# A change to a kernel

A Trainium2 kernel in Tile. Each change is traced through the code before it is run; then its result is given, and at the end why.

## The inputs

From the reference program:

~~~python
D_MODEL = 1024
BATCH = 1
SEQ = 512
DEPTH = 2
GRID_W = 64
CTX_LEN = 256
N_MIXERS = 3
N_RET = len(range(0, DEPTH, N_MIXERS))
N_HG = len(range(1, DEPTH, N_MIXERS))
N_M2 = len(range(2, DEPTH, N_MIXERS))
NORM_EPS = 1e-6
RET_HEADS = 4
RET_DK = D_MODEL // RET_HEADS
RET_DV = 2 * RET_DK
RET_PROJ = 2 * RET_HEADS * RET_DK + 2 * RET_HEADS * RET_DV
RET_CHUNK = 64
ROPE_BASE = 10000.0
HG_DK = 128
HG_HEADS = D_MODEL // HG_DK
HG_PROJ = 5 * D_MODEL
HG_CHUNK = 32
M2_DINNER = 2 * D_MODEL
M2_HEADDIM = 64
M2_HEADS = M2_DINNER // M2_HEADDIM
M2_GROUPS = 4
M2_HPG = M2_HEADS // M2_GROUPS
M2_DSTATE = 128
M2_CONV_DIM = M2_DINNER + 2 * M2_GROUPS * M2_DSTATE
M2_PROJ = M2_DINNER + M2_CONV_DIM + 2 * M2_HEADS
M2_CONV_W = 3
M2_CHUNK = 64
FFN_HIDDEN = 2816
FFN_CONV_W = 3
kernel_name = 'hybrid_ret_hgrn2_ssd_prefix_dit'
~~~

The reference program's inputs, by name, type and shape:

~~~text
x: float32 [1, 512, 1024]
c: float32 [1, 1024]
ctx: float32 [1, 256, 1024]
c_ctx: float32 [1024]
ada_w: float32 [2, 1024, 6144]
ada_b: float32 [2, 6144]
norm_g: float32 [2, 4, 1024]
ret_w_in: float32 [1, 1024, 6144]
ret_w_out: float32 [1, 2048, 1024]
ret_decay: float32 [1, 2, 4]
ret_gn: float32 [1, 2048]
hg_w_in: float32 [1, 1024, 5120]
hg_w_out: float32 [1, 1024, 1024]
hg_lb: float32 [2, 1024]
hg_gn: float32 [1, 1024]
m2_w_in: float32 [0, 1024, 5184]
m2_w_out: float32 [0, 2048, 1024]
m2_conv_w: float32 [0, 3, 3072]
m2_conv_b: float32 [0, 3072]
m2_dt_bias: float32 [0, 2, 32]
m2_a_log: float32 [0, 2, 32]
m2_d: float32 [0, 32]
m2_gn: float32 [0, 2048]
ffn_w_up: float32 [2, 1024, 5632]
ffn_conv_w: float32 [2, 3, 2816]
ffn_conv_b: float32 [2, 2816]
ffn_w_down: float32 [2, 2816, 1024]
~~~

## The kernel

This version passes the check below. Parts that the changes do not touch are left out, as marked.

~~~python
from collections import deque
from contextlib import ExitStack
import numpy as np
import concourse.bass as bass
import concourse.tile as tile
from concourse import mybir
F32 = mybir.dt.float32
F32R = mybir.dt.float32r
U8 = mybir.dt.uint8
AF = mybir.ActivationFunctionType
ALU = mybir.AluOpType
P = 128
D = 1024
NF = 8
TL = 512
TC = 256
T = TL + TC
W = 256
EPS = 1e-6
FT = 22
TINY = 1e-37
LAT = slice(0, TL)
CTX = slice(TL, T)
# ... lines 24 to 29 stand in the diff
        pool = lambda name, **kw: es.enter_context(tc.tile_pool(name=name, bufs=1, **kw))
        self.cp = pool("const")
        self.wp = pool("weights")
        self.up = pool("acts")
        self.dp = pool("scratch", space=bass.MemoryType.DRAM)
        self.pm = pool("psum", space=bass.MemoryType.PSUM)
    def acc(self, name, n=512):
        return self.pm.tile([P, 512], F32, tag="mm", name=name, bufs=6)[:, :n]
    def sml(self, name, n=512):
        return self.pm.tile([P, 512], F32, tag="sc", name=name, bufs=2)[:, :n]
    def const(self, name, dt=F32, pool=None, eng=None):
        ap = self.t[name]
        tl = (pool or self.cp).tile(list(ap.shape), dt, name="c_" + name)
        (eng or self.nc.scalar).dma_start(tl, ap)
        return tl
    def split(self, hi, lo, raw, eng=None):
        self.nc.scalar.activation(hi, raw, AF.Copy)
        (eng or self.nc.vector).tensor_tensor(lo, raw, hi.bitcast(F32), ALU.subtract)
    def wraw(self, srcs, kn, n, name):
        raw = self.wp.tile([P, kn, n], F32, tag="raw", name="r" + name, bufs=2)
        o = 0
        for s in srcs:
            self.nc.sync.dma_start(raw[:, :, o : o + s.shape[2]], s)
            o += s.shape[2]
        return raw
    def weights(self, srcs, kn, n, name, eng=None):
        raw = self.wraw(srcs if isinstance(srcs, list) else [srcs], kn, n, name)
        hi = self.wp.tile([P, kn, n], F32R, tag="hi", name="h" + name, bufs=2)
        lo = self.wp.tile([P, kn, n], F32R, tag="lo", name="l" + name, bufs=2)
        step = 1 if n == 512 else 2
        for k in range(0, kn, step):
            ks = slice(k, k + step)
            self.split(hi[:, ks], lo[:, ks], raw[:, ks], eng)
        return hi, lo
    def mm3g(self, outs, ks):
        nc = self.nc
        n = 3 * len(ks)
        for o, s in outs:
            i = 0
            for lh, ll, rh, rl in ks:
                for a, b in ((lh, rh), (lh, rl), (ll, rh)):
                    nc.tensor.matmul(o, a, b[:, s], start=(i == 0), stop=(i == n - 1))
                    i += 1
                yield 3 * o.shape[1]
    def mm3(self, outs, ks):
        for _ in self.mm3g(outs, ks):
            pass
# ... lines 77 to 85 stand in the diff
        return r
    def setup(self):
        nc, cp = self.nc, self.cp
        cT = self.const("cT", eng=nc.sync)
        self.fold, self.ada_b, self.norm_g, self.sel = (self.const(c) for c in ("fold", "ada_b", "norm_g", "sel"))
        self.rsel, self.ident = self.const("rsel"), self.const("ident")
        self.ones = cp.tile([P, P], F32, name="ones")
        nc.vector.memset(self.ones, 1.0)
        self.sc = cp.tile([P, NF, 32], F32, name="sc")
        nc.vector.memset(self.sc, 0.0)
        nc.scalar.activation(self.sc[:, :, 0:2], cT, AF.Silu)
        nc.vector.tensor_scalar(self.norm_g, self.norm_g, -0.5 / D, None, ALU.mult)
        self.mod = [cp.tile([P, 6, NF, 2], F32, name=f"mod{i}") for i in range(2)]
        self.rows = cp.tile([P, 2, 256], F32, name="rows")
        self.eps = cp.tile([P, 1], F32, name="eps")
        nc.vector.memset(self.eps, EPS)
        self.mv = {}
        self.gains = {k: self.dp.tile([2, D], F32, name=f"gain{k[0]}{k[1]}") for k in ((0, 2), (0, 5), (1, 2), (1, 5))}
        self.fill, self.acc_due, self.fin_due = deque(), None, None
    def small_params(self, tmp):
        nc, cp = self.nc, self.cp
        dec = self.const("ret_decay", eng=nc.sync)
        mk = lambda nm: cp.tile([P, 8], F32, name="lg_" + nm)
        x = tmp("lgs")
        nx, e, z, z2, s, w = (x[:, 8 * j : 8 * j + 8] for j in range(6))
        self.ret_lg, self.ret_nlg = mk("lg"), mk("nlg")
# ... lines 112 to 116 left out
        nc.vector.tensor_tensor(w, nx, w, ALU.subtract)
        nc.vector.scalar_tensor_tensor(e, w, 1.0, e, ALU.add, ALU.mult)
        nc.vector.tensor_scalar(w, e, 2.0, None, ALU.add)
# ... lines 120 to 134 left out
        mk = lambda nm: cp.tile([P, NF], F32, name="lb_" + nm)
# ... lines 136 to 147 left out
    def ada_mm(self, nm, raw, c):
        nc = self.nc
        rows = self.rows[:, c % 2]
        ps = self.sml("ada" + nm, 256)
# ... lines 152 to 164 left out
    def ada_now(self, i, s, c, big):
        nm = f"{i}_{s}_{c}"
        raw = big([P, NF, 256], F32, "rada" + nm)
# ... lines 168 to 170 left out
        rows = self.ada_mm(nm, raw, c)
# ... lines 172 to 178 left out
    def ada(self, i, s, spread=False):
        nc = self.nc
        scr = self.dp.tile([1 if spread else 4, 2, D], F32, name=f"ascr{i}_{s}")
        rows = self.rows
        load = lambda c: self.wraw([self.ada_src(i, s, c)], NF, 256, f"ada{i}_{s}_{c}")
        def part(c):
            rw = self.ada_mm(f"{i}_{s}_{c}", load(c), c)
            for v in range(2):
                nc.scalar.dma_start(scr[:, v, c * 256 : c * 256 + 256], rw[v:P:32, :])
# ... lines 188 to 235 left out
        ps = self.sml(f"adag{i}_{s}", P)[0:16]
# ... lines 237 to 246 left out
    def filler(self, n):
        for _ in range(n):
            if self.fill:
                self.fill.popleft()()
            elif self.acc_due:
                self.acc_due()
                self.acc_due = None
            elif self.fin_due:
                self.fin_due()
                self.fin_due = None
# ... lines 257 to 267 left out
        return self.up.tile(shape, dt, tag="u", name=name, bufs=4)
    def new_u(self, name):
        return [self.ubuf([P, 4, T], F32R, f"u{name}{j}") for j in range(4)]
    def uhl(self, u, k, s=ALL):
        return u[k // 4][:, k % 4, s], u[2 + k // 4][:, k % 4, s]
    def norm_in(self, nm, chunk, hsrc, mods, u, big, tmp, late):
        nc = self.nc
        t0, v = chunk
        cs = slice(t0, t0 + W)
        pair = lambda x, p: x[:, 2 * p : 2 * p + 2]
        hx = big([P, NF + 4, W], F32, "hc" + nm)
        yield "new"
        hc, sums = hx[:, :NF], hx[:, NF:]
        nc.sync.dma_start(hc, hsrc.rearrange("(f p) t -> p f t", p=P)[:, :, cs])
        yield "dma"
        for p in range(4):
            q = pair(sums, p // 2) if p % 2 == 0 else tmp(f"qh{p}{nm}").rearrange("p (a t) -> p a t", a=2)
            nc.scalar.activation(q, pair(hc, p), AF.Square)
            if p % 2:
                nc.vector.tensor_tensor(pair(sums, p // 2), pair(sums, p // 2), q, ALU.add)
        yield "sq_h"
        ps = self.sml(f"npsh{nm}", W)
        nc.vector.tensor_tensor(pair(sums, 0), pair(sums, 0), pair(sums, 1), ALU.add)
        self.colsum(ps, [sums[:, j] for j in range(2)])
        r = tmp(f"rh{nm}")
        rb = self.rstd(r[:, :W], r[:, W:], ps, D).unsqueeze(1).broadcast_to([P, 2, W])
        yield "norm_h"
        for p in range(4):
            (nc.gpsimd if p > 1 else nc.vector).tensor_tensor(pair(hc, p), pair(hc, p), rb, ALU.mult)
        yield "unit"
        A = mods()
        for p in range(4):
            uu = [pair(u[j + p // 2][:, :, cs], p % 2) for j in (0, 2)]
            for f in range(2):
                x, a = hc[:, 2 * p + f], A[:, 2 * p + f, v : v + 1]
                nc.scalar.activation(uu[0][:, f], x, AF.Copy, scale=a)
                nc.vector.scalar_tensor_tensor(uu[1][:, f], x, a, uu[0][:, f].bitcast(F32), ALU.mult, ALU.subtract)
            yield f"u{p}"
        for p in range(4):
            self.modulate(pair(hc, p), pair(A, p), pair(late(), p), v)
            self.split(*(pair(u[j + p // 2][:, :, cs], p % 2) for j in (0, 2)), pair(hc, p))
        yield "late"
    def handover(self, nm, y, hsrc, gain, mods, u, hdst, nb, big, tmp):
        nc = self.nc
        per = y[0].shape[1]
        hx = [big([P, 3, D], F32, f"hx{nm}{j}") for j in range((nb + 2) // 3)]
        if nb % 3:
# ... lines 315 to 365 stand in the diff
            for x in g:
                if x == label:
                    break
    def modulate(self, x, A, B, v):
        for f in range(2):
            self.nc.gpsimd.tensor_scalar(x[:, f], x[:, f], A[:, f, v : v + 1], B[:, f, v : v + 1], ALU.mult, ALU.add)
    def evac(self, y, b, c, ps, first):
        per = y[0].shape[1]
        dst = y[b // per][:, b % per, c * 512 : c * 512 + 512]
        if first:
            self.nc.scalar.activation(dst, ps, AF.Copy)
# ... lines 377 to 442 stand in the diff
        wi = self.t["ret_w_in"].rearrange("(k p) n -> p k n", p=P)
        A = [self.ada_now(0, 1, c, big) for c in range(4)]
        B = [self.ada_now(0, 0, c, big) for c in range(4)]
        h = [self.norm_in(f"in{ci}", ch, self.t["hT"], lambda: self.modvec(0, "A1"), u, big, tmp,
                          lambda: self.mod[0][:, 0]) for ci, ch in enumerate(BOTH)]
        def go(*gs):
            for g in gs:
                next(g, None)
        ws = [None, None]
        def lw(z):
            raw = self.wraw([wi[:, :, 1024 * z : 1024 * z + 256]], NF, 256, f"rl{z}")
            hi = self.wp.tile([P, NF, 256], F32R, tag="hi", name=f"hrl{z}", bufs=2)
            lo = self.wp.tile([P, NF, 256], F32R, tag="lo", name=f"lrl{z}", bufs=2)
            ws[z] = (hi, lo)
            yield
            for k in range(0, NF, 2):
                ks = slice(k, k + 2)
                self.split(hi[:, ks], lo[:, ks], raw[:, ks], None if z == 0 and k > 2 else nc.gpsimd)
                yield
        w0, w1 = lw(0), lw(1)
        to, (h0, h1, h2) = self.to, h
        go(*A)
        for g in h:
            to(g, "new")
        go(*B)
        with self.tc.manual_schedule(engines={mybir.EngineType.Activation}):
            go(A[0], A[0], A[1])
            to(h0, "dma")
            go(A[1], A[0])
            to(h0, "sq_h")
            go(A[1])
            to(h0, "norm_h", "unit")
            go(A[2], A[2], A[3], w0, A[3], A[2])
# ... lines 476 to 487 left out
        bs = self.mod[0][:, 0]
        bx = tmp("bx", 256).rearrange("p (k m) -> p k m", m=32)
        wb = [self.cp.tile([P, 2, 2], F32, name=f"wb{z}") for z in range(2)]
        def wbias(z):
            ps = self.sml(f"wb{z}", 256)
            for n, w in enumerate(ws[z]):
# ... lines 494 to 497 left out
            rows = self.rows[:, z]
            nc.scalar.activation(rows, ps, AF.Copy)
            yield
            pt = self.sml(f"wbt{z}", 4)
            for m in range(2):
                nc.tensor.matmul(pt[:, 2 * m : 2 * m + 2], rows[:, m * P : m * P + P], self.fold, start=True, stop=True)
# ... lines 504 to 506 left out
            yield
        wbs = [wbias(z) for z in range(2)]
        def split_b():
            nc.vector.memset(bx, 0.0)
            nc.vector.tensor_copy(bx[:, :, 0:2], bs)
        def each(ps):
            for j in range(4):
                epi(j, ps[j], wb[j // 2][:, j % 2])
        hooks = {
            (0, 1): lambda: to(h1, "norm_h", "unit"),
            (0, 2): lambda: (to(h1, "u3"), to(h2, "norm_h", "unit"), go(B[0])),
            (0, 3): lambda: (go(B[1], B[0]), extra()),
            (1, 0): lambda: (go(B[2], B[1]), to(h2, "u3")),
            (1, 1): lambda: go(B[3], B[2]),
            (1, 2): lambda: (go(B[3]), split_b(), to(h0, "late")),
            (1, 3): lambda: go(wbs[0]),
# ... lines 523 to 529 stand in the diff
        nc, t, tc = self.nc, self.t, self.tc
        wi = t["ret_w_in"].rearrange("(k p) n -> p k n", p=P)
        wo = t["ret_w_out"].rearrange("(k p) n -> p k n", p=P)
        es = ExitStack()
        rp = es.enter_context(tc.tile_pool(name="ret", bufs=1))
        big = lambda s, dt, n: rp.tile(s, dt, tag="b", name=n, bufs=7)
        tmp = lambda n, w=TL, dt=F32: rp.tile([P, TL], dt, tag="t", name=n, bufs=7)[:, :w]
        ogd = [self.dp.tile([P, 4, T], F32, name=f"ogd{h}") for h in range(3)]
        def strips(h):
            T1 = rp.tile([P, 896], F32, tag="T1", name=f"T1_{h}")
            T2 = rp.tile([P, 640], F32, tag="T2", name=f"T2_{h}")
            gf, ngb = self.ret_lg[:, h : h + 1], self.ret_nlg[:, 4 + h : 5 + h]
            def piece(dst, base, g, mask):
                w = dst.shape[1]
                nc.gpsimd.iota(dst, [[1, w]], base=base, channel_multiplier=-1, allow_small_or_imprecise_dtypes=True)
                nc.scalar.activation(dst, dst, AF.Exp, scale=g)
                if mask:
                    nc.gpsimd.affine_select(dst, dst, [[mask, w]], ALU.is_ge, 0.0, base=mask * base,
                                            channel_multiplier=-mask)
            for dst, n, bf, bb, m in ((T1, 448, -384, -384, 1), (T2, 320, 128, -640, 0)):
                for o in range(0, dst.shape[1], n):
                    s = slice(o, o + n)
                    tb = tmp(f"tb{h}{n}{o}", n)
                    piece(dst[:, s], o + bf, gf, m)
                    piece(tb, o + bb, ngb, -m)
                    nc.gpsimd.tensor_tensor(dst[:, s], dst[:, s], tb, ALU.add)
            return T1, T2
        def proj(col0, ncols, name, epi):
            for c in range(0, ncols, 256):
                wh, wl = self.weights(wi[:, :, col0 + c : col0 + c + 256], NF, 256, f"{name}{c}")
                for m in range(2):
                    pl, pc = self.acc(f"{name}l{c}{m}"), self.acc(f"{name}c{c}{m}", TC)
                    ms = slice(m * P, m * P + P)
                    self.mm3([(pl, LAT), (pc, CTX)],
# ... lines 564 to 567 left out
        def rot(X, h, which, j, pl, wb=None):
# ... lines 569 to 580 left out
        def flat(X, h, which, j, pc, wb=None):
# ... lines 582 to 590 left out
        def qk(h):
            X = [big([P, 2, 2, T], F32R, f"qk{which}_{h}") for which in range(2)]
# ... lines 593 to 595 left out
            for which in range(2):
                proj(which * 1024 + h * 256, 256, f"qk{which}_{h}_",
                     lambda j, pl, pc, which=which: epi(which, j, pl, pc))
            return X
        def vproj(h):
            vh, vl = big([P, 6, 512], F32R, f"vh{h}"), big([P, 6, 512], F32R, f"vl{h}")
            c0 = 2048 + h * 512
            ws = [self.weights(wi[:, 4 * c : 4 * c + 4, c0 : c0 + 512], 4, 512, f"v{h}_{c}", None if h or c else nc.gpsimd)
                  for c in range(2)]
            def mm(ps, s, c):
                ss = slice(s * P, s * P + P)
                for k in range(4):
                    uh, ul = self.uhl(u, 4 * c + k, ss)
                    wh, wl = ws[c][0][:, k], ws[c][1][:, k]
# ... lines 610 to 612 left out
            def tok(s, ps=None):
# ... lines 614 to 618 left out
                sm = rp.tile([P, 2], F32, tag="vs", name=f"vs{h}_{s}", bufs=2)
# ... lines 620 to 624 left out
            pss = [self.acc(f"v{h}_{s}") for s in range(2)] if h == 0 else [None] * 2
# ... lines 626 to 632 left out
        def attend(h, q, k, v, T1, T2):
# ... lines 634 to 673 left out
            def squares(ts, width):
                sq = [tmp(f"sq{h}{width}{d}", width) for d in range(4)]
# ... lines 676 to 688 left out
            def step(i):
# ... lines 690 to 696 left out
        def gate(h, on):
            og = [big([P, 4, T], F32R, f"og{j}_{h}") for j in range(2)] if h == 3 else None
            late = []
            def epi(m, pl, pc):
# ... lines 701 to 705 left out
                def rest():
                    for sg, s in sgs:
                        nc.vector.scalar_tensor_tensor(on[:, m, s], sg, self.ret_gn[:, h * 4 + m : h * 4 + m + 1],
                                                       on[:, m, s], ALU.mult, ALU.mult)
                    if og:
                        self.split(og[0][:, m], og[1][:, m], on[:, m])
# ... lines 712 to 722 left out
        with tc.manual_schedule(engines={mybir.EngineType.SP}):
# ... lines 724 to 729 left out
            def part(j, ps, wb):
                (rot if ps.shape[1] == TL else flat)(X0, 0, j // 2, j % 2, ps, wb)
# ... lines 732 to 735 left out
        st = strips(0)
        q, k = X0
        v = vproj(0)
        for h in range(4):
            on = attend(h, q, k, v, *st)
            if h < 3:
                st = strips(h + 1)
# ... lines 743 to 751 left out
        for h in range(3):
            alloc = self.ubuf if h < 2 else big
            ogs.append([alloc([P, 4, T], F32R, f"ogr{j}_{h}") for j in range(2)])
            for k in range(4):
                self.split(ogs[h][0][:, k], ogs[h][1][:, k], ogf[h][:, k])
        ogs.append(og)
        y = [big([P, 3, D], F32, f"yr{j}") for j in range(2)]
        for c in range(2):
            outs = [self.acc(f"wo{c}{b}") for b in range(6)]
            for h in range(3):
                wh, wl = self.weights(wo[:, 4 * h : 4 * h + 4, c * 512 : c * 512 + 512], 4, 512, f"wo{c}{h}")
                for b, ps in enumerate(outs):
                    for k in range(4):
                        xh, xl = (ogs[h][z][:, k, b * P : b * P + P] for z in range(2))
                        for z, (l, r) in enumerate(((xh, wh), (xh, wl), (xl, wh))):
                            nc.tensor.matmul(ps, l, r[:, k], start=(h == 0 and k == 0 and z == 0),
                                             stop=(h == 2 and k == 3 and z == 2))
                    if h == 2:
                        self.evac(y, b, c, ps, True)
                self.filler(1 + (h == 1))
        self.ada_end()
        w = [self.weights(wo[:, 12:16, c * 512 : c * 512 + 512], 4, 512, f"wot{c}") for c in range(2)]
        outs = self.tail(w, lambda k: (og[0][:, k], og[1][:, k]), y, 6, lambda nb: mk(nb, y, big, tmp), nxt)
        es.close()
# ... lines 776 to 784 stand in the diff
        wd = t["ffn_w_down"][i].rearrange("(k p) n -> p k n", p=P)
        both = nb == 6
        width = T if both else TL
        toks = [LAT, CTX] if both else [LAT]
        es = ExitStack()
        fp = es.enter_context(self.tc.tile_pool(name=f"ffn{i}", bufs=1))
        cw, cb = self.const("conv_w", pool=fp), self.const("conv_b", pool=fp)
        big = lambda s, dt, n: fp.tile(s, dt, tag="b", name=n, bufs=7)
        banks = lambda: [(self.acc(f"f{self.uid()}", s.stop - s.start), s) for s in toks]
        def conv(mt, pa):
            c = fp.tile([P, T], F32, tag="c", name=f"c{i}{mt}", bufs=4)
            w = lambda j: cw[:, i, j, mt : mt + 1]
            for ps, s in pa:
                nc.scalar.activation(c[:, s], ps, AF.Identity, bias=cb[:, i, mt : mt + 1], scale=w(1))
                L = 64 if s is LAT else TC
                c3 = c[:, s].rearrange("p (r l) -> p r l", l=L)
                p3 = ps.rearrange("p (r l) -> p r l", l=L)
                nc.vector.scalar_tensor_tensor(c3[:, :, 1:], p3[:, :, : L - 1], w(0), c3[:, :, 1:],
                                               ALU.mult, ALU.add)
                nc.vector.scalar_tensor_tensor(c3[:, :, : L - 1], p3[:, :, 1:], w(2), c3[:, :, : L - 1],
                                               ALU.mult, ALU.add)
            nc.scalar.activation(c[:, :width], c[:, :width], AF.Gelu_apprx_tanh)
            return c
        def gated(c, pv, hi, lo):
            for ps, s in pv:
                nc.vector.tensor_tensor(c[:, s], ps, c[:, s], ALU.mult)
            self.split(hi, lo, c[:, :width])
        tmp = lambda n: fp.tile([P, T], F32, tag="c", name=n, bufs=4)[:, :TL]
        sizes = (6, 6, 6, 4)
        gts, y = [], []
        def gview(k, part):
            gt = gts[part]
            if k >= 4 and len(gt) == 2:
                gt.append(big([P, 4, T], F32R, f"gt{i}{part}2"))
            v = lambda hl: (gt[hl][:, k] if k < 4 else gt[2][:, hl * 2 + k - 4])[:, :width]
            return v(0), v(1)
        def down(part):
# ... lines 822 to 824 left out
            for c in range(2):
                outs = [self.acc(f"f{self.uid()}") for _ in range(nb)]
                for k1 in range(0, nt, 3):
                    wh, wl = self.weights(wd[:, k0 + k1 : k0 + k1 + 3, c * 512 : c * 512 + 512], 3, 512,
                                          f"d{i}{part}{c}{k1}")
                    for b, ps in enumerate(outs):
                        for k in range(3):
                            xh, xl = (z[:, b * P : b * P + P] for z in gview(k1 + k, part))
                            for z, (l, r) in enumerate(((xh, wh), (xh, wl), (xl, wh))):
                                nc.tensor.matmul(ps, l, r[:, k], start=(k1 + k == 0 and z == 0),
                                                 stop=(k1 + k == nt - 1 and z == 2))
                        if k1 + 3 == nt:
                            self.evac(y, b, c, ps, part == 0)
                self.filler(1)
        unit = 0
        for part, nt in enumerate(sizes):
            gts.append([big([P, 4, T], F32R, f"gt{i}{part}{j}") for j in range(2)])
            for pr in range(nt // 2):
# ... lines 843 to 846 left out
                else:
                    wa = self.weights(wu[:, :, m0 * P : m0 * P + 256], NF, 256, f"ua{i}_{m0}")
                    wv = self.weights(wu[:, :, FT * P + m0 * P : FT * P + m0 * P + 256], NF, 256, f"uv{i}_{m0}")
                    for m in range(2):
                        ms = slice(m * P, m * P + P)
                        pa, pv = banks(), banks()
                        self.mm3(pa, [(wa[0][:, k, ms], wa[1][:, k, ms], *self.uhl(u, k)) for k in range(NF)])
                        c = conv(m0 + m, pa)
                        self.mm3(pv, [(wv[0][:, k, ms], wv[1][:, k, ms], *self.uhl(u, k)) for k in range(NF)])
                        gated(c, pv, *gview(2 * pr + m, part))
                        self.filler(1)
                unit += 1
                if part and pr == 0:
                    down(part - 1)
        if nxt is None:
            self.ada_end()
        w = [self.weights(wd[:, FT - 4 : FT, c * 512 : c * 512 + 512], 4, 512, f"dt{i}{c}") for c in range(2)]
        outs = self.tail(w, lambda k: gview(k, 3), y, nb, lambda nb: mk(nb, y, big, tmp), nxt)
# ... lines 865 to 875 stand in the diff
        wo = t["hg_w_out"].rearrange("(k p) n -> p k n", p=P)
        es = ExitStack()
        hp = es.enter_context(tc.tile_pool(name="hgrn", bufs=1))
        ies = ExitStack()
        ip = ies.enter_context(tc.tile_pool(name="heads", bufs=1))
        tl = lambda shape, tag, name, bufs: ip.tile(shape, F32, tag=tag, name=name, bufs=bufs)
        tmp = lambda n, w=TL: hp.tile([P, TL], F32, tag="t", name=n, bufs=8)[:, :w]
        mf = tl([P, 7, P], "L", "mf", 3)
        nc.scalar.dma_start(mf, t["masks"])
        masks = hp.tile([P, 7, P], U8, name="masks")
        nc.vector.tensor_copy(masks, mf)
        ident = self.ident
        half = lambda n: hp.tile([P, 4, TL], F32, tag="og", name=n, bufs=2)
        og = [half(f"hog{j}") for j in range(2)]
# ... lines 890 to 892 left out
        def vpart(h, ss):
            if not ss[0]:
                vs[h] = (self.weights(wi[:, :, 3072 + P * h : 3072 + P * h + 256], NF, 256, f"hv{h}"), [])
            (wh, wl), out = vs[h]
            for s in ss:
                ps = self.acc(f"hv{h}{s}", 256)
                yield from self.mm3g([(ps, ALL)], [(*self.uhl(u, k, slice(s * P, s * P + P)), wh[:, k], wl[:, k])
                                                   for k in range(NF)])
                out.append(tl([P, 256], "v", f"hv{h}{s}", 9))
                nc.scalar.activation(out[-1], ps, AF.Copy)
        def project(h, z, outs=None, between=()):
            AK = hp.tile([P, 2, 2, T], F32, tag="AK", name=f"AK{h}", bufs=2)
            A, K = AK[:, 0], AK[:, 1]
            oml, lb = self.oml[:, h : h + 1], self.lb[:, h : h + 1]
            z.update(A=A, K=K)
            done = 0
            for j, k in ((1, 2), (0, 4)):
# ... lines 910 to 916 stand in the diff
                    else:
                        ms = slice(m * P, m * P + P)
                        o = [(self.acc(f"hp{self.uid()}"), LAT)]
                        if j:
                            o.append((self.acc(f"hp{self.uid()}", TC), CTX))
                        yield from self.mm3g(o, [(wh[:, k_, ms], wl[:, k_, ms], *self.uhl(u, k_)) for k_ in range(NF)])
                    done += 1
                    if j:
                        for ps, s in o:
                            nc.scalar.activation(A[:, m, s], ps, AF.Sigmoid)
                            nc.scalar.activation(K[:, m, s], ps, AF.Sigmoid, scale=-1.0)
                        nc.gpsimd.tensor_scalar(A[:, m], A[:, m], oml, lb, ALU.mult, ALU.add)
                    else:
                        s, ps = tmp(f"qg{h}{m}"), o[0][0]
# ... lines 931 to 936 left out
        def attend(h, z):
            A, K, q, g = z["A"], z["K"], z["q"], z["g"]
            v = lambda n: vs[h - h % 2][1][n][:, (h % 2) * P : (h % 2) * P + P]
            k0 = tmp(f"k0{h}")
            nc.gpsimd.tensor_tensor(k0, K[:, 0, LAT], K[:, 1, LAT], ALU.add)
            Q = tl([P, 2, TL], "Q", f"Q{h}", 2)
            nc.vector.tensor_tensor(Q[:, 0], q, A[:, 0, LAT], ALU.mult)
            nc.gpsimd.tensor_tensor(Q[:, 1], q, A[:, 1, LAT], ALU.mult)
            tots, cur = [A], A
            for li in range(7):
                n = T >> (li + 1)
                nt = tl([P, 2, n], f"T{li}", f"T{li}_{h}", 1 if li < 6 else 2)
                pr = cur.rearrange("p d (n l) -> p d n l", l=2)
                nc.gpsimd.tensor_tensor(nt, pr[:, :, :, 0], pr[:, :, :, 1], ALU.mult)
# ... lines 951 to 954 left out
            for n in range(4):
                for b in range(2):
                    rows = slice(64 * b, 64 * b + 64)
# ... lines 958 to 960 left out
            for b in range(2):
                rows = slice(64 * b, 64 * b + 64)
                nc.vector.tensor_tensor(DG[rows, :, rows], n4(ps)[rows, :, rows],
                                        ident[rows, rows].unsqueeze(1).broadcast_to([64, 4, 64]), ALU.mult)
            for li in range(7):
# ... lines 966 to 974 left out
                for X, d, hd in ((K, 0, 0), (K, 1, 1), (Q, 0, 1), (Q, 1, 0)):
                    nb = X.shape[2] // (2 * hh)
# ... lines 977 to 981 left out
                for n in range(4):
                    for b in range(2):
                        rows, cols = (slice(64 * z, 64 * z + 64) for z in (b, b ^ x))
                        nc.tensor.matmul(ck(ps, n)[rows, cols], ck(L[:, 0], n)[:, rows], ck(L[:, 1], n)[:, cols],
                                         start=True, stop=True, tile_position=(0, 64 * b))
                for b in range(2):
                    rows, cols = (slice(64 * z, 64 * z + 64) for z in (b, b ^ x))
# ... lines 989 to 992 left out
            order = ((4, 5, 0, 1, 2, 3), (5, 4, 3, 2, 1, 0))
# ... lines 994 to 1002 left out
            for d in range(2):
                st = tl([P, P], "s0", f"s0{h}{d}", 2)
# ... lines 1005 to 1067 left out
        for _ in chain(project(0, z, outs0), vpart(0, range(3))):
# ... lines 1069 to 1086 left out
        outs = self.tail(w, lambda k: (gh[1][:, k], gh[3][:, k]), y, 4, lambda nb: mk(nb, y, big, tmp), nxt, 1)
        es.close()
        return outs
    def run(self):
        with self.tc.manual_schedule(engines={mybir.EngineType.PE}):
            self.body()
# ... lines 1093 to 1101 left out
            def mk(nb, y, big, tmp):
                mods = lambda: (self.modvec(nxt[0], nxt[1]), self.mod[nxt[0]][:, nxt[2]])
                return self.handover(nm, y, hsrc, gain, mods, None if nxt is None else u(), hdst, nb, big, tmp)
# ... lines 1105 to 1110 left out
        outs = self.retention(u0, mk1, (lambda: self.ffn_lead(0), u1))
# ... lines 1112 to 1114 left out
        outs = self.ffn(0, outs, u1(), 6, mk2, (self.hgrn_lead, u2))
        self.ada(1, 5)
        outs = self.hgrn(outs, u2(), mk3, (lambda: self.ffn_lead(1), u3))
# ... lines 1118 to 1123 left out
        cs = np.stack([np.cos(ang.astype(np.float64)), np.sin(ang.astype(np.float64)) * sgn], 1)
# ... lines 1125 to 1181 left out
~~~

## The check

Each version is built for the chip and then run in the instruction-level simulator with its race detector on. The run must end, and the outputs must be finite and agree with the reference within bounds. A version can fail by a data race, a semaphore race, a deadlock, NaN or inf, wrong values, a read of memory that it has not written, or a refusal by the build. The simulator fills memory that was never written with NaN and refuses most reads of bytes that still belong to an earlier tile. Tile gives a tile its slot at its first write; tiles of one tag take their slots in the order in which the code first writes them, while other ready work may be reordered; a deadlock over slots is found when the kernel is built. The race detector takes semaphore waits and drains, with what follows from them, as order. Queue order serves between TensorE's matmuls and transposes, except in the row-tile case below; on another engine it does not order a compute instruction's write after an earlier compute instruction's read, whatever the distance. It also counts as data races, when nothing orders them, two engines on one PSUM bank and 32-partition quadrant, reads included; two matmuls from different row tiles of one tiling mode into one bank and quadrant; and two Pool instructions in which different Q7 cores both read or both write the same 16 partitions, the cores being counted from each operand's start partition. A wait on an engine's compute instruction covers its earlier compute instructions. Most reads of SBUF or PSUM bytes last written under another tensor's name are refused, padding included.

## Change 1, to the kernel above

~~~diff
--- before.py
+++ after.py
@@ -24,6 +24,35 @@
 ALL = slice(None)
 BOTH = [(0, 0), (256, 0), (512, 1)]
 LATENT = BOTH[:2]
+class Step:
+    def __init__(self, eng, cost, deps, rank, emit, slack):
+        self.eng, self.cost, self.deps, self.rank, self.emit, self.slack = eng, cost, deps, rank, emit, slack
+        self.end = None
+class Plan:
+    def __init__(self):
+        self.steps = []
+    def add(self, eng, cost, deps, rank, emit, slack=0.0):
+        self.steps.append(Step(eng, cost, list(deps), rank, emit, slack))
+        return self.steps[-1]
+    def run(self):
+        free = {"PE": 0.0, "ACT": 0.0, "DVE": 0.0}
+        left = list(self.steps)
+        now = 0.0
+        while left:
+            ready = lambda s: max([d.end + 0.1 + s.slack for d in s.deps], default=0.0)
+            known = [s for s in left if all(d.end is not None for d in s.deps)]
+            for eng in free:
+                can = [s for s in known if s.eng == eng and ready(s) <= now and free[eng] <= now]
+                if can:
+                    s = min(can, key=lambda s: s.rank)
+                    s.emit()
+                    s.end = free[eng] = now + s.cost
+                    left.remove(s)
+                    known.remove(s)
+            known = [s for s in left if all(d.end is not None for d in s.deps)]
+            nxt = [max(ready(s), free[s.eng]) for s in known]
+            if left:
+                now = max(now, min(nxt))
 class Net:
     def __init__(self, es, tc, t):
         self.tc, self.nc, self.t = tc, tc.nc, t
@@ -77,9 +106,13 @@
     def colsum(self, out, parts):
         for j, a in enumerate(parts):
             self.nc.tensor.matmul(out, self.ones, a, start=(j == 0), stop=(j == len(parts) - 1))
+    def newton(self, r, ssum):
+        self.refine(r[:, 0:1], r[:, 1:2], ssum, D)
     def rstd(self, r, w, ssum, n):
+        self.nc.scalar.activation(r, ssum, AF.Abs_reciprocal_sqrt, bias=self.eps, scale=1.0 / n)
+        return self.refine(r, w, ssum, n)
+    def refine(self, r, w, ssum, n):
         nc = self.nc
-        nc.scalar.activation(r, ssum, AF.Abs_reciprocal_sqrt, bias=self.eps, scale=1.0 / n)
         nc.vector.tensor_tensor(w, r, r, ALU.mult)
         nc.vector.scalar_tensor_tensor(w, ssum, n * EPS, w, ALU.add, ALU.mult)
         nc.vector.scalar_tensor_tensor(r, w, -3.0 * n, r, ALU.add, ALU.mult)
@@ -315,51 +348,90 @@
             g = hx[-1][:, 2:3]
         else:
             g = big([P, 3, D], F32, "gr" + nm)[:, 0:2]
-        small = lambda n, w: self.cp.tile([P, w], F32, tag=f"sm{w}", name=f"{n}{nm}", bufs=6)
-        def load():
-            rows = hsrc.rearrange("(b p) d -> p b d", p=P)
-            for j, x in enumerate(hx):
-                n = min(3, nb - 3 * j)
-                nc.sync.dma_start(x[:, :n], rows[:, 3 * j : 3 * j + n])
-            for v in range(g.shape[1]):
-                nc.scalar.dma_start(g[:, v], self.gains[gain][v : v + 1].broadcast_to([P, D]))
-        def block(b):
-            ts, v = slice(b * P, b * P + P), int(b >= 4)
-            yb, hb = y[b // per][:, b % per], hx[b // 3][:, b % 3]
-            ss = small(f"ss{b}", 4)
-            r = small(f"r{b}", 2)
+        small = lambda n, w: self.cp.tile([P, w], F32, tag=f"sm{w}", name=f"{n}{nm}", bufs=12)
+        rows = hsrc.rearrange("(b p) d -> p b d", p=P)
+        for j, x in enumerate(hx):
+            n = min(3, nb - 3 * j)
+            nc.sync.dma_start(x[:, :n], rows[:, 3 * j : 3 * j + n])
+        for v in range(g.shape[1]):
+            nc.scalar.dma_start(g[:, v], self.gains[gain][v : v + 1].broadcast_to([P, D]))
+        yb = lambda b: y[b // per][:, b % per]
+        hb = lambda b: hx[b // 3][:, b % 3]
+        if u is not None:
+            A, B = mods()
+        def norms(b, tails):
+            ts, v, pr = slice(b * P, b * P + P), int(b >= 4), b // 2
+            ss, r, q, dg = {}, {}, {}, {}
+            add = self.plan.add
+            half = lambda c: slice(c * 512, c * 512 + 512)
+            def evac(c):
+                if not c:
+                    ss[0] = small(f"ss{b}", 4)
+                nc.vector.tensor_tensor(yb(b)[:, half(c)], tails[c].ps, yb(b)[:, half(c)], ALU.add)
+            def square(c):
+                nc.scalar.activation(tmp(f"sq{nm}{b}{c}"), yb(b)[:, half(c)], AF.Square, accum_out=ss[0][:, c : c + 1])
+            def start(d, x):
+                d[0] = small(f"{'rq'[d is q]}{b}", 2)
+                nc.scalar.activation(d[0][:, 0:1], x, AF.Abs_reciprocal_sqrt, bias=self.eps, scale=1.0 / D)
+            sq = []
             for c in range(2):
-                cs = slice(c * 512, c * 512 + 512)
-                ps = yield
-                nc.vector.tensor_tensor(yb[:, cs], ps, yb[:, cs], ALU.add)
-                nc.scalar.activation(tmp(f"sq{nm}{b}{c}"), yb[:, cs], AF.Square, accum_out=ss[:, c : c + 1])
-            nc.vector.tensor_tensor(ss[:, 2:3], ss[:, 0:1], ss[:, 1:2], ALU.add)
-            ry = self.rstd(r[:, 0:1], r[:, 1:2], ss[:, 2:3], D)
-            nc.vector.scalar_tensor_tensor(yb, yb, ry, g[:, v], ALU.mult, ALU.mult)
-            nc.vector.tensor_tensor(hb, hb, yb, ALU.add)
+                e = add("DVE", 0.67, [tails[c]], (pr, 0), lambda c=c: evac(c))
+                tails[c].freed = e
+                sq.append(add("ACT", 0.75, [e], (pr, 1), lambda c=c: square(c)))
+            n = add("DVE", 0.16, sq, (-1,), lambda: nc.vector.tensor_tensor(ss[0][:, 2:3], ss[0][:, 0:1], ss[0][:, 1:2],
+                                                                            ALU.add))
+            n = add("ACT", 0.28, [n], (-1,), lambda: start(r, ss[0][:, 2:3]))
+            n = add("DVE", 0.55, [n], (-1,), lambda: self.newton(r[0], ss[0][:, 2:3]))
             if u is None:
-                nc.sync.dma_start(hdst[ts], hb)
-                yield "end"
-                return
-            nc.gpsimd.dma_start(hdst[ts], hb)
-            nc.scalar.activation(yb, hb, AF.Square, accum_out=ss[:, 3:4])
-            r2 = small(f"q{b}", 2)
-            rh = self.rstd(r2[:, 0:1], r2[:, 1:2], ss[:, 3:4], D)
-            nc.scalar.activation(yb, hb, AF.Copy, scale=rh)
-            yield "z"
-            A, B = mods()
-            z = yb.rearrange("p (f c) -> p f c", c=P)
-            for j in range(2):
-                ps = self.sml(f"tr{nm}{b}{j}")
-                for f in range(4):
-                    nc.tensor.transpose(ps[:, f * P : f * P + P], z[:, 4 * j + f], self.ident)
-                for f in range(4):
-                    k = 4 * j + f
-                    nc.scalar.activation(z[:, k], ps[:, f * P : f * P + P], AF.Identity,
-                                         scale=A[:, k, v : v + 1], bias=B[:, k, v : v + 1])
-                self.split(u[j][:, :, ts], u[2 + j][:, :, ts], z[:, 4 * j : 4 * j + 4])
-            yield "u"
-        return load, [block(b) for b in range(nb)]
+                for c in range(2):
+                    cs = half(c)
+                    n = add("DVE", 1.35, [n], (pr, 2), lambda cs=cs: (
+                        nc.vector.scalar_tensor_tensor(yb(b)[:, cs], yb(b)[:, cs], r[0][:, 0:1], g[:, v, cs],
+                                                       ALU.mult, ALU.mult),
+                        nc.vector.tensor_tensor(hb(b)[:, cs], hb(b)[:, cs], yb(b)[:, cs], ALU.add),
+                        (nc.sync, nc.scalar)[c].dma_start(hdst[ts, cs], hb(b)[:, cs])))
+                return None
+            n = add("DVE", 1.28, [n], (pr, 2), lambda: nc.vector.scalar_tensor_tensor(
+                yb(b), yb(b), r[0][:, 0:1], g[:, v], ALU.mult, ALU.mult))
+            n = add("DVE", 1.23, [n], (pr, 2), lambda: (
+                nc.vector.tensor_tensor(hb(b), hb(b), yb(b), ALU.add), nc.gpsimd.dma_start(hdst[ts], hb(b))))
+            n = add("ACT", 1.23, [n], (pr, 3), lambda: nc.scalar.activation(yb(b), hb(b), AF.Square,
+                                                                           accum_out=ss[0][:, 3:4]))
+            n = add("ACT", 0.28, [n], (-1,), lambda: start(q, ss[0][:, 3:4]))
+            n = add("DVE", 0.55, [n], (-1,), lambda: self.newton(q[0], ss[0][:, 3:4]))
+            def diag():
+                dg[0] = self.cp.tile([P, P], F32, tag="diag", name=f"dg{nm}{b}", bufs=4)
+                nc.vector.tensor_scalar(dg[0], self.ident, q[0][:, 0:1], None, ALU.mult)
+            n = add("DVE", 0.25, [n], (-1,), diag)
+            return n, dg
+        def turn(pr, ready):
+            add, v, cs = self.plan.add, int(pr == 2), slice(pr * W, pr * W + W)
+            done = []
+            for j in range(4):
+                ps = {}
+                def cross(j=j, ps=ps):
+                    ps[0] = self.sml(f"tr{nm}{pr}{j}").rearrange("p (f t) -> p f t", f=2)
+                    for f in range(2):
+                        for z, (_, dg) in enumerate(ready):
+                            k = 2 * j + f
+                            nc.tensor.matmul(ps[0][:, f, z * P : z * P + P], hb(2 * pr + z)[:, k * P : k * P + P], dg[0],
+                                             start=True, stop=True)
+                x = yb(2 * pr + j // 2).rearrange("p (f t) -> p f t", f=4)[:, j % 2 * 2 : j % 2 * 2 + 2]
+                hi, lo = (u[z + j // 2][:, j % 2 * 2 : j % 2 * 2 + 2, cs] for z in (0, 2))
+                def mod(j=j, ps=ps, x=x):
+                    for f in range(2):
+                        k = 2 * j + f
+                        nc.scalar.activation(x[:, f], ps[0][:, f], AF.Identity, scale=A[:, k, v : v + 1],
+                                             bias=B[:, k, v : v + 1])
+                prev = self.cross[-2:][:1] if len(self.cross) > 1 else []
+                t = add("PE", 0.45, [n for n, _ in ready] + prev, (0,), cross, 1.0)
+                m = add("ACT", 0.95, [t], (pr, 4), mod)
+                self.cross.append(m)
+                e = add("ACT", 0.62, [m], (pr, 5), lambda hi=hi, x=x: nc.scalar.activation(hi, x, AF.Copy))
+                done.append(add("DVE", 0.67, [e], (pr, 6), lambda hi=hi, lo=lo, x=x: nc.vector.tensor_tensor(
+                    lo, x, hi.bitcast(F32), ALU.subtract)))
+            return done
+        return norms, turn
     @staticmethod
     def to(g, *labels):
         for label in labels:
@@ -377,66 +449,100 @@
         else:
             self.nc.vector.tensor_tensor(dst, ps, dst, ALU.add)
     def tail(self, w, x, y, nb, mk, nxt, mid=None):
-        load, gens = mk(nb)
-        load()
-        for g in gens:
-            next(g)
-        def part(b, c, kr, ps):
+        self.plan, self.cross = Plan(), []
+        add = self.plan.add
+        norms, turn = mk(nb)
+        def part(step, b, c, kr):
+            if step.ps is None:
+                step.ps = self.acc(f"tl{self.uid()}")
             for k in kr:
                 xh, xl = (z[:, b * P : b * P + P] for z in x(k))
                 for z, (l, r) in enumerate(((xh, w[c][0]), (xh, w[c][1]), (xl, w[c][0]))):
-                    self.nc.tensor.matmul(ps, l, r[:, k], start=(k == 0 and z == 0), stop=(k == 3 and z == 2))
-            if kr[-1] == 3:
-                gens[b].send(ps)
+                    self.nc.tensor.matmul(step.ps, l, r[:, k], start=(k == 0 and z == 0), stop=(k == 3 and z == 2))
         order = [(b, c) for b in range(nb - 2) for c in range(2)] + [(nb - 2 + b, c) for c in range(2) for b in range(2)]
         n0 = 2 if mid is None else 4
-        pss = [self.acc(f"tl{self.uid()}") for _ in range(n0)]
-        for e, ps in zip(order, pss):
-            part(*e, range(3), ps)
+        parts = []
+        def begin(st, b, c, kr):
+            st.emit = lambda: part(st, b, c, kr)
+        for n, (b, c) in enumerate(order):
+            st = add("PE", 2.73 if n >= n0 else 2.05, [], (1, n + (n >= n0) * 20), None)
+            st.ps = None
+            begin(st, b, c, range(4) if n >= n0 else range(3))
+            parts.append(st)
         if mid is not None:
-            self.filler(mid)
-        for e, ps in zip(order, pss):
-            part(*e, range(3, 4), ps)
-        done = 0
-        for n, (b, c) in enumerate(order[n0:], n0):
-            part(b, c, range(4), self.acc(f"tl{self.uid()}"))
-            if nxt and n >= 6 and n % 2 == 0 and done < nb - 3:
-                next(gens[done])
-                done += 1
-        if not nxt:
-            return None
-        load, ctx = nxt[0]()
-        ws = [z() for z in load]
-        turn = lambda b: lambda: next(gens[b])
-        if nb == 6:
-            hooks = {(0, 0): turn(3), (0, 2): turn(4), (1, 0): turn(5)}
-        else:
-            turn(1)()
-            hooks = {(0, 0): turn(2), (0, 1): turn(3)}
-        return self.lead(ws, ctx, nxt[1](), BOTH if nb == 6 else LATENT, hooks)
+            add("PE", 0.5, [], (1, 18), lambda: self.filler(mid))
+        last = list(parts)
+        for n, (b, c) in enumerate(order[:n0]):
+            st = add("PE", 0.68, [parts[n]], (1, 19, n), None)
+            def rest(n=n, b=b, c=c):
+                part(parts[n], b, c, range(3, 4))
+                last[n].ps = parts[n].ps
+            st.emit = rest
+            last[n] = st
+        by = {e: last[n] for n, e in enumerate(order)}
+        ready = [norms(b, [by[b, c] for c in range(2)]) for b in range(nb)]
+        for n in range(6, len(order)):
+            parts[n].deps.append(last[n - 6].freed)
+        outs = None
+        if nxt:
+            outs = self.lead(*nxt[0](), nxt[1](), BOTH if nb == 6 else LATENT,
+                             [turn(p, ready[2 * p : 2 * p + 2]) for p in range(nb // 2)],
+                             [by[nb - 1, c] for c in range(2)], [p.freed for p in last[-6:]])
+        with self.tc.manual_schedule(engines={mybir.EngineType.Activation, mybir.EngineType.DVE}):
+            self.plan.run()
+        return outs and outs()
     def uid(self):
         self.n_uid = getattr(self, "n_uid", 0) + 1
         return self.n_uid
-    def lead(self, ws, ctx, u, chunks, hooks):
-        pl = [self.acc(f"ld{self.uid()}") for _ in range(4)]
-        pc = [None] * 4
-        self.lead_ps = pl, pc
-        for z in range(2):
-            if ctx[z]:
-                bank = self.acc(f"ld{self.uid()}")
-                pc[2 * z], pc[2 * z + 1] = bank[:, :TC], bank[:, TC : 2 * TC]
+    def lead(self, specs, ctx, u, chunks, us, freed, banks):
+        add, nc = self.plan.add, self.nc
+        wt, need, pl, pc = [], [], [], [None] * 4
+        for z, (srcs, name) in enumerate(specs):
+            raw = self.wraw(srcs, NF, 256, name)
+            hl = []
+            wt.append(hl)
+            need.append([])
+            for k in range(0, NF, 2):
+                ks = slice(k, k + 2)
+                def hi(ks=ks, raw=raw, hl=hl, name=name):
+                    if not hl:
+                        hl.extend(self.wp.tile([P, NF, 256], F32R, tag=t, name=t[0] + name, bufs=2) for t in ("hi", "lo"))
+                    nc.scalar.activation(hl[0][:, ks], raw[:, ks], AF.Copy)
+                e = add("ACT", 0.6, [freed[z]], (-1 if z == 0 else 1, 9), hi)
+                need[z].append(add("DVE", 0.67, [e], (-1 if z == 0 else 1, 9), lambda ks=ks, raw=raw, hl=hl: (
+                    nc.vector.tensor_tensor(hl[1][:, ks], raw[:, ks], hl[0][:, ks].bitcast(F32), ALU.subtract))))
+        def piece(ci, t0, v, j):
+            if not pl:
+                pl.extend(self.acc(f"ld{self.uid()}") for _ in range(4))
+                for z in range(2):
+                    if ctx[z]:
+                        bank = self.acc(f"ld{self.uid()}")
+                        pc[2 * z], pc[2 * z + 1] = bank[:, :TC], bank[:, TC : 2 * TC]
+            wh, wl = wt[j // 2]
+            ms = slice(j % 2 * P, j % 2 * P + P)
+            self.mm3([(pc[j] if v else pl[j][:, t0 : t0 + W], slice(t0, t0 + W))],
+                     [(wh[:, k, ms], wl[:, k, ms], *self.uhl(u, k)) for k in range(NF)])
         for ci, (t0, v) in enumerate(chunks):
             for j in range(4):
-                if v and pc[j] is None:
-                    continue
+                if not v or ctx[j // 2]:
+                    add("PE", 2.88, us[ci] + need[j // 2] + banks[:4], (2, ci, j), lambda ci=ci, t0=t0, v=v, j=j:
+                        piece(ci, t0, v, j), 0.2)
+        return lambda: [[(pl[j], LAT)] + ([(pc[j], CTX)] if pc[j] is not None else []) for j in range(4)]
+    def lead_in(self, ws, u, hooks):
+        pl = [self.acc(f"ld{self.uid()}") for _ in range(4)]
+        pc = []
+        for z in range(2):
+            bank = self.acc(f"ld{self.uid()}")
+            pc += [bank[:, :TC], bank[:, TC : 2 * TC]]
+        self.lead_ps = pl, pc
+        for ci, (t0, v) in enumerate(BOTH):
+            for j in range(4):
                 wh, wl = ws[j // 2]
                 ms = slice(j % 2 * P, j % 2 * P + P)
                 o = pc[j] if v else pl[j][:, t0 : t0 + W]
-                cs = slice(t0, t0 + W)
-                self.mm3([(o, cs)], [(wh[:, k, ms], wl[:, k, ms], *self.uhl(u, k)) for k in range(NF)])
+                self.mm3([(o, slice(t0, t0 + W))], [(wh[:, k, ms], wl[:, k, ms], *self.uhl(u, k)) for k in range(NF)])
                 if (ci, j) in hooks:
                     hooks[ci, j]()
-        return [[(pl[j], LAT)] + ([(pc[j], CTX)] if pc[j] is not None else []) for j in range(4)]
     def first(self, u, big, tmp, extra, epi):
         nc = self.nc
         pair = lambda x, p: x[:, 2 * p : 2 * p + 2]
@@ -523,7 +629,7 @@
             (2, 0): lambda: (go(wbs[1], wbs[0]), to(h1, "late")),
             (2, 1): lambda: (go(wbs[1]), each(self.lead_ps[0])),
         }
-        self.lead(ws, (True, True), u, BOTH, hooks)
+        self.lead_in(ws, u, hooks)
         each(self.lead_ps[1])
         to(h2, "late")
     def retention(self, u, mk, nxt):
@@ -776,9 +882,7 @@
         return outs
     def ffn_lead(self, i):
         wu = self.t["ffn_w_up"][i].rearrange("(k p) n -> p k n", p=P)
-        def load(c):
-            return self.weights(wu[:, :, c : c + 256], NF, 256, f"fl{i}{c}", None if c else self.nc.gpsimd)
-        return [lambda: load(0), lambda: load(FT * P)], (i == 0, i == 0)
+        return [([wu[:, :, c : c + 256]], f"fl{i}{c}") for c in (0, FT * P)], (i == 0, i == 0)
     def ffn(self, i, outs0, u, nb, mk, nxt):
         nc, t = self.nc, self.t
         wu = t["ffn_w_up"][i].rearrange("(k p) n -> p k n", p=P)
@@ -865,11 +969,10 @@
         es.close()
         return outs
     def hgrn_lead(self):
-        return [lambda: self.hgrn_w(0, 1, 2, self.nc.gpsimd), lambda: self.hgrn_w(0, 0, 4)], (True, False)
-    def hgrn_w(self, h, j, k, eng=None):
+        return [(self.hgrn_src(0, *jk), f"hl{jk[0]}") for jk in ((1, 2), (0, 4))], (True, False)
+    def hgrn_src(self, h, *cols):
         wi = self.t["hg_w_in"].rearrange("(k p) n -> p k n", p=P)
-        col = lambda j: wi[:, :, 1024 * j + P * h : 1024 * j + P * h + P]
-        return self.weights([col(j), col(k)], NF, 256, f"hw{h}{j}{k}", eng)
+        return [wi[:, :, 1024 * j + P * h : 1024 * j + P * h + P] for j in cols]
     def hgrn(self, outs0, u, mk, nxt):
         nc, t, tc = self.nc, self.t, self.tc
         wi = t["hg_w_in"].rearrange("(k p) n -> p k n", p=P)
@@ -910,7 +1013,7 @@
                 if not j:
                     yield from between
                 if not outs:
-                    wh, wl = self.hgrn_w(h, j, k)
+                    wh, wl = self.weights(self.hgrn_src(h, j, k), NF, 256, f"hw{h}{j}{k}")
                 for m in range(2):
                     if outs:
                         o = outs[done]
~~~

### Trace

1. The diff in order.
- `Step`/`Plan`: a build-time list scheduler; it decides emission order on PE, ACT and DVE and touches no memory.
- `newton`/`refine`: `rstd` is split into its ACT start and its DVE part.
- `handover`: generators become `norms` and `turn`. Tags `sm4` and `sm2` go from 6 to 12 buffers, a new `diag` tag has 4 x 512 B, and the transposes become matmuls by a diagonal into the `sc` banks.
- `tail`: all PE parts, evacuations and the next phase's lead become plan steps. `mm` banks and the `filler(mid)` call are moved.
- `lead`: raw weights are loaded at planning time, and hi/lo are split in the plan. The old form becomes `lead_in`.
- `ffn_lead`, `hgrn_lead`, `hgrn_src`: they return sources, not weights.

2. Scheduler. Does `run` stop? `now` advances to the least `max(ready, free)`, computed by the same expression that is tested afterwards, so each pass emits something. Dependencies run part n -> `last[n-6].freed` -> part n-6, and cross j -> mod j-2; neither has a cycle. Rank tuples hold only integers. This closes.

3. Numbers in the transpose. `cross` computes `hb.T @ dg` with `dg[t,t] = q[t]`, so out[f,t] = hb[t,f]*q[t], the old scaled transpose. The factor left by `refine` reaches `A` as before. Each bank gets four groups of 128 columns, each one start/stop matmul. The Trainium skill's PSUM page says that `first_mm` clears bits, not data, so earlier columns stay. This closes.

4. Aliasing in `turn`. `x` is a quarter pair of `yb(2*pr + j//2)`, written by `mod` after `cross`. The cross depends on both diagonals, each after the second Square, the last use of that `yb`. `hb` is not rewritten. This closes.

5. `ss[0]` is made in `evac(0)` and read later. For blocks 4 and 5 the c=0 part (index 8 or 9) precedes c=1 (10 or 11), so `evac(0)` is emitted first. Twelve `sm2` tiles serve nb = 6 (two per block). This closes.

6. `mm` banks, six. Part n >= 6 is emitted only after the evacuation of n-6, so at most six are live. Lead pieces wait for `banks[:4]`, leaving at most two tail banks beside four of `pl`. The `pc` banks are first written at ci = 2, whose `us[2]` needs blocks 4 and 5 evacuated. `last[n].ps` is set by `rest` before `evac` reads it. This closes.

7. `diag`, four slots. Block 4's diagonal needs block 0's released by cross j = 3 of pair 0. Part 10 ends near 11 x 2.73 = 30 us and its diagonal comes about 8 us later. Pair 0's parts end near 11 us and its crosses near 27 us. The crosses are emitted first, so this closes. With nb = 4 there are only four diagonals.

8. `sc`, two slots. `prev` makes cross j wait for the mod of j-2, so both slots rotate after their readers are emitted. This closes.

9. `hi`/`lo`, two slots each. Tail weights `w[0]`, `w[1]` hold both. The lead's z = 0 split depends on `freed[0]`, the PE part (nb-1, 0), which is the last use of `w[0]` because (nb-2, 0) precedes it. z = 1 waits for the last part. This closes for the plan itself.

10. `raw`, two slots. `lead` runs `raw = self.wraw(srcs, NF, 256, name)` for z = 0 and 1 while planning, before `self.plan.run()`. These DMAs are the first writes of two `raw` tiles, after the splits of the tail weights were emitted. In order, the lead therefore holds both slots until its own hi/lo steps have read them. Does anything in the plan ask for a third `raw`?

11. In `hgrn`, `self.tail(..., nxt, 1)` sets mid = 1, and the plan has `add("PE", 0.5, [], (1, 18), lambda: self.filler(mid))`. It is emitted after the four three-k parts (ranks (1,0) to (1,3)) and before the rests (1,19,n). `filler` runs `self.fill.popleft()()`. In `ada`, `part(c)` is `self.ada_mm(..., load(c), c)` with `load` calling `self.wraw`, which writes a `raw` tile.

12. Trace of that case, nb = 4. Slots 1 and 2 belong to lead raw 0 and raw 1. The filler's raw is the third, so its DMA waits for the release of lead raw 0. That release needs the z = 0 splits, whose first ACT write needs a `hi` slot, freed only when PE finishes part (3,0). PE is under `manual_schedule`, so it keeps emission order: the filler's `ada_mm` matmuls stand before the rests and before parts 4 to 7, (3,0) among them. PE waits for the filler raw, which waits for lead raw 0, which waits for a later PE part. That is a cycle.

13. Did the old order have it? Before, `self.filler(mid)` ran before `ws = [z() for z in load]`, so the filler's raw preceded the lead's raws. The change reverses the two.

14. Is the queue non-empty there? `body` calls `self.ada(1, 5)` just before `hgrn`, the gain it feeds is used only in the last tail, and `ffn` calls `ada_end` when `nxt is None`. One filler in the tail thus plausibly pops a weight part. The lines that fill the queue, and those of `hgrn` that might empty it first, are left out; if only `acc_due` or nothing remained, no raw would be asked for.

15. Other places. The retention and ffn tails pass mid = None, so no filler stands between the lead raws and their readers. `hgrn_src` keeps the columns of `hgrn_w`. The `diag` and `sm` growth is about 3 KiB; the total cannot be formed from the printed lines. Output DMAs in the last handover follow the add that writes `hb`.

16. Weighing. Steps 2 to 9 close. The one open cycle is that of steps 10 to 12: it does not depend on timing but on the filler popping a part that loads weights. The forecast is a slot deadlock in the hgrn tail, found at the build. If the queue held no such part, the riskiest access would be the lead's `hi` write over `w[0]`, closed by `freed[0]`, and the version would pass.

Verdict before the run: it deadlocks (chance of passing: 36 in 100).

### Result

The version deadlocked.

~~~text
DeadlockException: Deadlock detected!
Tile rada1_5_2_15416 (needed by I-15417, InstDMACopy from kernel.py::81) is waiting for a slot of tag 'raw' of pool 'weights' (bufs=2); all of that tag's slots are held by rfl10_15370, rfl12816_15372.
If the tiles on a line above must be live at the same time, raise bufs= for their tag or give some of them another tag.
  line 1281, in kernel: with tile.TileContext(nc, schedule_with_timeline_sim=True) as tc:
~~~

## Trying a fix

Steps 10 to 12 found this fault. `rada1_5_2` is the weight load of the filler's `ada(1, 5)` part, and `rfl10` and `rfl12816` are the two lead raws issued at planning time. They hold both `raw` slots (`bufs=2`). The lead loads must be issued after the filler.

~~~diff
--- before.py
+++ after.py
@@ -499,6 +499,8 @@
         wt, need, pl, pc = [], [], [], [None] * 4
         for z, (srcs, name) in enumerate(specs):
-            raw = self.wraw(srcs, NF, 256, name)
-            hl = []
+            raw, hl = {}, []
+            def load(raw=raw, srcs=srcs, name=name):
+                raw[0] = self.wraw(srcs, NF, 256, name)
+            ld = add("PE", 0.0, [], (1, 18, 1 + z), load)
             wt.append(hl)
             need.append([])
@@ -508,8 +510,8 @@
                     if not hl:
                         hl.extend(self.wp.tile([P, NF, 256], F32R, tag=t, name=t[0] + name, bufs=2) for t in ("hi", "lo"))
-                    nc.scalar.activation(hl[0][:, ks], raw[:, ks], AF.Copy)
-                e = add("ACT", 0.6, [freed[z]], (-1 if z == 0 else 1, 9), hi)
+                    nc.scalar.activation(hl[0][:, ks], raw[0][:, ks], AF.Copy)
+                e = add("ACT", 0.6, [freed[z], ld], (-1 if z == 0 else 1, 9), hi)
                 need[z].append(add("DVE", 0.67, [e], (-1 if z == 0 else 1, 9), lambda ks=ks, raw=raw, hl=hl: (
-                    nc.vector.tensor_tensor(hl[1][:, ks], raw[:, ks], hl[0][:, ks].bitcast(F32), ALU.subtract))))
+                    nc.vector.tensor_tensor(hl[1][:, ks], raw[0][:, ks], hl[0][:, ks].bitcast(F32), ALU.subtract))))
         def piece(ci, t0, v, j):
             if not pl:
~~~

Ranks (1, 18, 1) and (1, 18, 2) place both lead loads after the filler at (1, 18) and before the rests at (1, 19, n). The filler's raw then needs only a slot of the tail weights, whose splits are already emitted, and its readers precede the lead loads. No space or tile is added. The remaining risk is a second fault behind the deadlock, in the later phases or in the race check, since the build stopped here. Chance of passing: 77 in 100.

The patched version passed the check.

The run confirms that issuing the lead loads after the filler removes the deadlock; the patched version was not run on a chip. The patch cures the fault. "must be issued after the filler" is too strong: the message also offers a larger `bufs=`. That the hgrn tail's splits "are already emitted" rests on left-out lines. Tails with `mid=None` give up their planning-time loads without needing to. No second place shows.

## Why change 1 failed

The case turns on a rule of Tile, printed with the check: tiles of one tag take their slots in the order of their first writes. Before the change, `self.filler(mid)` ran ahead of `ws = [z() for z in load]`. The filler's raw was thus written before the lead's raws, and the PE parts that free the lead's `hi` and `lo` slots never stood behind a load that waited on the lead.

On a chip. The build stops while the instructions are being ordered, so no program exists and nothing reaches a chip.

The trace in hindsight. The forecast was right, and steps 10 to 12 decided it. One number is off and did not matter: step 15 puts the `diag` and `sm` growth at about 3 KiB, but the printed sizes give 2,048 + 96 + 48 = 2,192 bytes per partition before padding. Step 14 rested on left-out lines for the queue; the tile name in the message settles that an `ada(1, 5)` part was popped there. Step 7's times of about 27 and 38 us were estimates, not run; the patched version leaves those `diag` lines unchanged. Step 15's space total stays unformed, but the patched version builds with the same tags.

To carry over. When a prefetch is moved to planning time ahead of deferred work, list every later request for the same tag and check that the slots' release does not wait, through data, other slots or a fixed engine order, on that later request.
